# A change to a kernel

A Trainium2 kernel in Tile. Each change is traced through the code before it is run; then its result is given, and at the end why.

## The inputs

From the reference program:

~~~python
D_MODEL = 1024
BATCH = 1
SEQ = 512
DEPTH = 2
CHUNK = 64
LEFT_CHUNKS = 8
BAND = (LEFT_CHUNKS + 1) * CHUNK
HEAD_DIM = 64
N_HEADS_A = 8
N_HEADS_C = 8
WIDTH_A = N_HEADS_A * HEAD_DIM
WIDTH_C = N_HEADS_C * HEAD_DIM
POOL_WINDOWS = (2, 4, 8, 16)
N_POOL_GROUPS = 4
POOL_GROUP_DIM = 128
WIDTH_B = N_POOL_GROUPS * POOL_GROUP_DIM
REL_CLIP = 128
N_REL = 2 * REL_CLIP + 1
N_BRANCHES = 3
D_FF = 2816
Q_BLOCK = 128
N_MOD = 9
EPS = 1e-6
NEG_INF = -1e30
SPLIT_SIZES = (WIDTH_A, WIDTH_A, WIDTH_A, WIDTH_B, WIDTH_C, WIDTH_C, WIDTH_C, N_HEADS_C, N_BRANCHES * D_MODEL)
D_IN = sum(SPLIT_SIZES)
SPLIT_POINTS = tuple(int(p) for p in np.cumsum(SPLIT_SIZES)[:-1])
kernel_name = "hybrid_chunk_causal_encoder"
_drawn_inputs = setup_inputs
def setup_inputs(seed: int = 0) -> dict:
    key = jax.random.key(seed)
    ks = jax.random.split(key, 18)
    nrm = lambda k, shape, s: jax.random.normal(k, shape, jnp.float32) * s
    return {
        "x": nrm(ks[0], (BATCH, SEQ, D_MODEL), 1.0),
        "c": nrm(ks[1], (BATCH, D_MODEL), 1.0),
        "w_ada": nrm(ks[2], (DEPTH, D_MODEL, N_MOD * D_MODEL), 0.5 * D_MODEL ** -0.5),
        "b_ada": nrm(ks[3], (DEPTH, N_MOD * D_MODEL), 0.02),
        "norm_gain": 1.0 + nrm(ks[4], (DEPTH, 3, D_MODEL), 0.05),
        "ffn_w_gate": nrm(ks[5], (DEPTH, 2, D_MODEL, D_FF), D_MODEL ** -0.5),
        "ffn_w_up": nrm(ks[6], (DEPTH, 2, D_MODEL, D_FF), D_MODEL ** -0.5),
        "ffn_w_down": nrm(ks[7], (DEPTH, 2, D_FF, D_MODEL), D_FF ** -0.5),
        "w_in": nrm(ks[8], (DEPTH, D_MODEL, D_IN), D_MODEL ** -0.5),
        "qk_gain": 1.0 + nrm(ks[9], (DEPTH, 4, HEAD_DIM), 0.05),
        "rel_bias": nrm(ks[10], (DEPTH, N_HEADS_A, N_REL), 0.5),
        "forget_bias": 1.0 + 3.0 * jax.random.uniform(ks[11], (DEPTH, N_HEADS_C), jnp.float32),
        "w_pool": nrm(ks[12], (DEPTH, N_POOL_GROUPS, POOL_GROUP_DIM, POOL_GROUP_DIM), POOL_GROUP_DIM ** -0.5),
        "pool_scale": 1.0 + nrm(ks[13], (DEPTH, WIDTH_B), 0.05),
        "w_branch": nrm(ks[14], (DEPTH, N_BRANCHES, WIDTH_A, D_MODEL), WIDTH_A ** -0.5),
        "w_out": nrm(ks[15], (DEPTH, D_MODEL, D_MODEL), D_MODEL ** -0.5),
    }
def setup_inputs(seed=0):
    import zlib
    import numpy as np
    out = dict(_drawn_inputs(seed))
    spreads = {}
    factors = {'norm_gain': 2.765, 'qk_gain': 8.0, 'rel_bias': 4.331, 'pool_scale': 5.154}
    for name, (base, spread) in spreads.items():
        noise = np.random.default_rng([zlib.crc32(name.encode()), seed]).standard_normal(out[name].shape)
        drawn = base * np.exp(spread * noise) if base else spread * noise
        out[name] = __import__('jax').numpy.asarray(drawn.astype(out[name].dtype))
    for name, factor in factors.items():
        out[name] = (out[name] * factor).astype(out[name].dtype)
    return out
~~~

## The kernel

This version passes the check below.

~~~python
import contextlib
import numpy as np
import concourse.bass as bass
import concourse.tile as tile
from concourse import mybir
from concourse.masks import make_identity
F32 = mybir.dt.float32
F32R = mybir.dt.float32r
I32 = mybir.dt.int32
AF = mybir.ActivationFunctionType
ALU = mybir.AluOpType
AX = mybir.AxisListType
P = 128
T = 512
D = 1024
KD = D // P
FF = 2816
KF = FF // P
L = 2
H = 8
HD = 64
NT = T // P
EPS = 1e-6
NEG = -1e30
BIG = 3.0e38
WINDOWS = (2, 4, 8, 16)
FVOFF = (0, 128, 384, 768)
FVLEN = 1280
def encoder_kernel(tc, xT, c, w_ada, b_ada, gains, w_gate, w_up, w_down, w_qkv, w_f, w_ubg,
                   qk_gain, rel, fbias, w_pool, pool_scale, w_branch, w_out, inv_cnt, w_first, out):
    nc = tc.nc
    pools = []
    def open_pool(**kw):
        p = tc.tile_pool(**kw)
        pools.append(p)
        return p.__enter__()
    cp = open_pool(name="consts", bufs=1)
    sb = open_pool(name="sb", bufs=1)
    ps = open_pool(name="ps", bufs=4, space=bass.MemoryType.PSUM)
    dr = open_pool(name="dr", bufs=1, space=bass.MemoryType.DRAM)
    mm = nc.tensor.matmul
    uid = [0]
    def nm(s):
        uid[0] += 1
        return f"{s}_{uid[0]}"
    def st(shape, dt, tag, bufs):
        return sb.tile(shape, dt, tag=tag, bufs=bufs, name=nm(tag))
    def acc(shape=(P, T)):
        return ps.tile(list(shape), F32, tag="acc", bufs=4, name=nm("acc"))
    def mmt(shape=(P, T)):
        return ps.tile(list(shape), F32, tag="mm", bufs=4, name=nm("mm"))
    def blk(tag, dt=F32R):
        bufs = {"xv": 4, "v2": 4, "k": 4, "qy": 9}[tag]
        return st([P, 2, T], dt, tag, bufs)
    def t1(cols=T):
        return st([P, cols], F32, "t1", 2)
    def t2(cols=T):
        return st([P, cols], F32, "t2", 3)
    pe = [0.0]
    tasks = []
    polling = [False]
    class Task:
        def __init__(self, due, fn):
            self.due, self.fn = due, fn
        def run(self):
            fn, self.fn = self.fn, None
            if fn is not None:
                fn()
    def later(delay, fn):
        t = Task(pe[0] + delay, fn)
        tasks.append(t)
        return t
    def poll(everything=False):
        if polling[0]:
            return
        polling[0] = True
        while True:
            ready = [t for t in tasks if t.fn is None or everything or t.due <= pe[0]]
            if not ready:
                break
            t = min(ready, key=lambda z: z.due)
            tasks.remove(t)
            t.run()
        polling[0] = False
    def triple(o, lh, ll, rh, rl, start, stop):
        poll()
        mm(o, lh, rh, start=start, stop=False)
        mm(o, lh, rl, start=False, stop=False)
        mm(o, ll, rh, start=False, stop=stop)
        pe[0] += 3.0 * max(o.shape[-1], 256) / T
    x_blocks = []
    for b in range(4):
        xb = blk("xv", F32)
        nc.sync.dma_start(xb, xT[:, 2 * b:2 * b + 2, :])
        x_blocks.append(xb)
    silc = cp.tile([P, D], F32, name="silc")
    crow = st([1, D], F32, "strip", 2)
    nc.scalar.dma_start(crow, c)
    nc.scalar.activation(crow, crow, AF.Silu)
    badac = cp.tile([P, L, 9, KD], F32, name="badac")
    nc.scalar.dma_start(badac, b_ada)
    gainc = cp.tile([P, L, 3, KD], F32, name="gainc")
    nc.scalar.dma_start(gainc, gains)
    qkgc = cp.tile([P, L, 4], F32, name="qkgc")
    nc.scalar.dma_start(qkgc, qk_gain)
    psc = cp.tile([P, L, 4], F32, name="psc")
    nc.scalar.dma_start(psc, pool_scale)
    fbc = cp.tile([H, L], F32, name="fbc")
    nc.scalar.dma_start(fbc, fbias)
    icnt = cp.tile([P, 4, 16], F32, name="icnt")
    nc.scalar.dma_start(icnt, inv_cnt)
    ident = cp.tile([P, P], F32, name="ident")
    make_identity(nc, ident)
    ones = cp.tile([P, P], F32, name="ones")
    nc.vector.memset(ones, 1.0)
    for i in range(2):
        pc = mmt()
        mm(pc, ones[0:1, :], crow[:, i * T:(i + 1) * T], start=True, stop=True)
        nc.vector.tensor_copy(silc[:, i * T:(i + 1) * T], pc)
    cmask = cp.tile([P, P], F32, name="cmask")
    nc.gpsimd.memset(cmask, 0.0)
    nc.gpsimd.affine_select(cmask, cmask, pattern=[[-1, P]], base=0, channel_multiplier=1,
                            compare_op=ALU.is_ge, fill=NEG)
    qg8 = cp.tile([P, L, 4], F32, name="qg8")
    nc.vector.tensor_scalar(qg8, qkgc, HD ** -0.5, None, op0=ALU.mult)
    hhi = cp.tile([P, KD, T], F32R, name="hhi")
    hlo = cp.tile([P, KD, T], F32R, name="hlo")
    x_dram = dr.tile([4, P, 2 * T], F32, name="x_dram")
    fv_dram = [dr.tile([H, FVLEN], F32, name=f"fv_dram{l}") for l in range(L)]
    modc = cp.tile([P, L, 9, KD], F32, name="modc")
    apre = cp.tile([P, L, 3, KD], F32, name="apre")
    def mod_step(l, j, d, tag="raw"):
        raw = st([P, D], F32, tag, 2 if tag != "raw" else 3)
        nc.sync.dma_start(raw, w_ada[l, j, d])
        m = modc[:, l, j, d:d + 1]
        nc.vector.tensor_tensor_reduce(out=raw, in0=raw, in1=silc, scale=1.0, scalar=badac[:, l, j, d:d + 1],
                                       op0=ALU.mult, op1=ALU.add, accum_out=m)
        s, kind = divmod(j, 3)
        if kind == 1:
            g = gainc[:, l, s, d:d + 1]
            nc.vector.scalar_tensor_tensor(apre[:, l, s, d:d + 1], m, 1.0, g, op0=ALU.add, op1=ALU.mult)
        if kind == 2:
            nc.vector.tensor_scalar(m, m, 0.5, None, op0=ALU.mult)
    mod_queue = [(l, j, d) for l in range(L) for j in range(9) for d in range(KD)][16:]
    mod_ptr = [0]
    mod_credit = [0.0]
    def mod_pop():
        if mod_ptr[0] < len(mod_queue):
            mod_step(*mod_queue[mod_ptr[0]])
            mod_ptr[0] += 1
    def mod_need(l, j):
        while mod_ptr[0] < min(len(mod_queue), (l * 9 + j + 1) * 8 - 16):
            mod_pop()
    MOD_RATE = 0.75
    in_ffn = [True]
    lo_share = [0, 0]
    gate = {}
    quiet = [0]
    @contextlib.contextmanager
    def behind(engine):
        if engine in gate:
            with tc.issue_after(gate[engine]):
                yield
        else:
            yield
    def wchunk(src, shape, side=True, spare=None, lo_eng=None):
        if lo_eng is None:
            lo_share[1] += 1
            lo_eng = nc.gpsimd if lo_share[0] and lo_share[1] % lo_share[0] == 0 else nc.vector
        if quiet[0] > 0:
            quiet[0] -= 1
            if quiet[0] == 0:
                gate.clear()
        elif side and in_ffn[0]:
            mod_credit[0] += MOD_RATE
            while mod_credit[0] >= 1.0:
                mod_credit[0] -= 1.0
                mod_pop()
        raw = st([P] + list(shape), F32, "raw", 3)
        nc.sync.dma_start(raw, src)
        if spare == "ptb":
            both = st([P, 2] + list(shape), F32R, "ptb", 2)
            hi, lo = both[:, 0], both[:, 1]
        elif spare == "strip":
            hi = st([P] + list(shape), F32R, "strip", 2)
            lo = st([P] + list(shape), F32R, "strip", 2)
        else:
            hi = st([P] + list(shape), F32R, "whi", 3)
            lo = st([P] + list(shape), F32R, "wlo", 3)
        with behind("scalar"):
            nc.scalar.copy(hi, raw)
        with behind("vector"):
            lo_eng.tensor_tensor(lo, raw, hi.bitcast(F32), op=ALU.subtract)
        return hi, lo
    def rsqrt(v, n):
        jt = st([P, n], I32, "nt_j", 2)
        nc.vector.tensor_scalar(jt, v.bitcast(I32), -0.5, 1597463007.0, op0=ALU.mult, op1=ALU.add)
        y = jt.bitcast(F32)
        for _ in range(3):
            q = st([P, n], F32, "nt_q", 1)
            u = st([P, n], F32, "nt_u", 1)
            z = st([P, n], F32, "nt_z", 2)
            nc.vector.tensor_tensor(q, y, y, op=ALU.mult)
            nc.vector.scalar_tensor_tensor(u, q, -0.5, v, op0=ALU.mult, op1=ALU.mult)
            nc.vector.scalar_tensor_tensor(z, u, 1.5, y, op0=ALU.add, op1=ALU.mult)
            y = z
        return y
    def xd(d):
        return x_blocks[d // 2][:, d % 2, :]
    HALF = T // 2
    class Norm:
        def __init__(self, l, s, xtag):
            self.l, self.s, self.xtag = l, s, xtag
            self.ssum = st([P, T], F32, "ssum", 1)
            self.xa = [None] * 4
            self.work = [None, None]
            self.state = [0, 0]
        def sq(self, d, hs):
            cols = slice(0, T) if hs is None else slice(hs * HALF, (hs + 1) * HALF)
            x = xd(d)[:, cols]
            n = cols.stop - cols.start
            if d == 0:
                nc.scalar.activation(self.ssum[:, cols], x, AF.Square)
            elif d < KD - 1:
                q = t1(T)[:, :n]
                nc.scalar.activation(q, x, AF.Square)
                nc.gpsimd.tensor_tensor(self.ssum[:, cols], self.ssum[:, cols], q, op=ALU.add)
            else:
                self.work[hs] = st([P, 1024], F32, "pta", 2)
                w = self.work[hs][:, :HALF]
                nc.scalar.activation(w, x, AF.Square)
                nc.vector.tensor_tensor(w, w, self.ssum[:, cols], op=ALU.add)
            if d % 2 == 0 and self.xa[d // 2] is None:
                self.xa[d // 2] = blk(self.xtag, F32)
            nc.scalar.activation(self.xa[d // 2][:, d % 2, cols], x, AF.Identity, scale=apre[:, self.l, self.s, d:d + 1])
        def front(self, hs, bank):
            if self.state[hs] > 0:
                return
            self.state[hs] = 1
            w = self.work[hs]
            pv = bank((P, 2))
            for t in range(2):
                mm(pv[:, t:t + 1], w[:, t * P:(t + 1) * P], ones[:, 0:1], start=True, stop=True)
            v = st([P, 2], F32, "nt_v", 2)
            nc.vector.tensor_scalar(v, pv, 1.0 / D, EPS, op0=ALU.mult, op1=ALU.add)
            r = rsqrt(v, 2)
            for t in range(2):
                nc.vector.tensor_scalar(w[:, HALF + t * P:HALF + (t + 1) * P], ident, r[:, t:t + 1], None, op0=ALU.mult)
        def back(self, hs, bank):
            if self.state[hs] > 1:
                return
            self.front(hs, bank)
            self.state[hs] = 2
            w = self.work[hs]
            rb = bank((P, HALF))
            mm(rb, ones, w[:, HALF:2 * HALF], start=True, stop=True)
            rbs = w[:, 2 * HALF:3 * HALF]
            nc.scalar.copy(rbs, rb)
            cols = slice(hs * HALF, (hs + 1) * HALF)
            for d in range(KD):
                b = modc[:, self.l, 3 * self.s, d:d + 1]
                t = self.xa[d // 2][:, d % 2, cols]
                if d in ON_DVE:
                    nc.vector.tensor_tensor(t, rb, t, op=ALU.mult)
                else:
                    nc.gpsimd.tensor_tensor(t, rbs, t, op=ALU.mult)
                hi = hhi[:, d, cols]
                a_ins = nc.scalar.activation(hi, t, AF.Identity, bias=b)
                v_ins = nc.vector.scalar_tensor_tensor(hlo[:, d, cols], t, b, hi.bitcast(F32),
                                                       op0=ALU.add, op1=ALU.subtract)
            gate["scalar"], gate["vector"] = a_ins.ins, v_ins.ins
    def split_to(hi, lo, src):
        nc.scalar.copy(hi, src)
        nc.vector.tensor_tensor(lo, src, hi.bitcast(F32), op=ALU.subtract)
    def k_outer(chunk_src, nch, lhs_rhs, before_last=None):
        if before_last is None:
            parts, nheld = [(None, slice(0, T), [acc() for _ in range(4)])], 2
        else:
            parts = [(hs, slice(hs * HALF, (hs + 1) * HALF), [b((P, HALF)) for _ in range(4)])
                     for hs, b in enumerate((mmt, acc))]
            nheld = 3
        def go(part, j, chunks):
            _, cols, accs = part
            for c, hi, lo in chunks:
                for kk in range(2):
                    a, b, x, y = lhs_rhs(hi[:, kk, :], lo[:, kk, :], 2 * c + kk, j)
                    triple(accs[j], a, b, x[:, cols], y[:, cols], start=(c == 0 and kk == 0),
                           stop=(c == nch - 1 and kk == 1))
        held = []
        for c in range(nch):
            if before_last is not None:
                quiet[0] = 2
            hi, lo = wchunk(chunk_src(c), (2, T))
            if c < nch - nheld:
                for part in parts:
                    for j in range(4):
                        go(part, j, [(c, hi, lo)])
            else:
                held.append((c, hi, lo))
        if before_last is not None:
            quiet[0] = 8
            before_last()
        for part in parts:
            for j in range(4):
                go(part, j, held[:-2])
            for j in range(4):
                go(part, j, held[-2:])
                yield j, part[0], part[2][j]
    def residual_tail(d, hs, acc_j, gate, nxt):
        cols = slice(0, T) if hs is None else slice(hs * HALF, (hs + 1) * HALF)
        x = xd(d)[:, cols]
        nc.vector.scalar_tensor_tensor(x, acc_j, gate, x, op0=ALU.mult, op1=ALU.add)
        if nxt is not None:
            nxt.norm.sq(d, hs)
            if d == KD - 1 and hs == 0:
                later(FRONT, lambda: nxt.norm.front(0, mmt))
                later(BACK, lambda: nxt.norm.back(0, mmt))
    FRONT, BACK, FRONT1, BACK1 = 8, 22, 16, 28
    ON_DVE = (0, 3, 6)
    class Ffn:
        def __init__(self, l, s):
            self.l, self.s, self.ms = l, s, 2 * s
            self.norm = None
        def gate_up(self, which, n, **kw):
            return wchunk((w_gate, w_up)[which][self.l, self.s, n], (KD, P), **kw)
        def prefetch(self, xtag):
            mod_need(self.l, 3 * self.ms + 1)
            self.norm = Norm(self.l, self.ms, xtag)
        def prefetch_weights(self):
            self.pre = [self.gate_up(0, 0, spare="ptb"), self.gate_up(1, 0, spare="ptb"), self.gate_up(0, 1, spare="strip")]
        def unit(self, o, w, cols=slice(0, T), ks=range(KD)):
            for k in ks:
                triple(o[:, cols], w[0][:, k, :], w[1][:, k, :], hhi[:, k, cols], hlo[:, k, cols],
                       k == 0, k == KD - 1)
        def act(self, n, pg, pu):
            sg = t1(T)
            nc.scalar.activation(sg, pg, AF.Silu)
            pr = t2(T)
            nc.vector.tensor_tensor(pr, pu, sg, op=ALU.mult)
            a = blk("qy" if n < 8 else "k")
            split_to(a[:, 0, :], a[:, 1, :], pr)
            return a
        def run(self, nxt):
            l, s, ms = self.l, self.s, self.ms
            in_ffn[0] = True
            for part, (f0, nf) in enumerate(((0, 12), (12, 10))):
                acts = []
                n = 0
                if part == 0 and self.norm is None:
                    acts = self.start()
                    n = 3
                elif part == 0:
                    g0, u0, g1 = self.pre
                    pg, pu, pg1 = mmt(), mmt(), mmt()
                    for hs in range(2):
                        self.norm.back(hs, acc if hs else mmt)
                        cols = slice(hs * HALF, (hs + 1) * HALF)
                        if hs == 0:
                            later(FRONT1, lambda: self.norm.front(1, acc))
                            later(BACK1, lambda: self.norm.back(1, acc))
                        for k in range(KD):
                            self.unit(pg, g0, cols, (k,))
                            self.unit(pu, u0, cols, (k,))
                        self.unit(pg1, g1, cols)
                    u1 = self.gate_up(1, 1)
                    acts.append(self.act(0, pg, pu))
                    pu1 = mmt()
                    self.unit(pu1, u1)
                    acts.append(self.act(1, pg1, pu1))
                    n = 2
                while n < nf:
                    g = self.gate_up(0, f0 + n)
                    u = self.gate_up(1, f0 + n)
                    pg, pu = mmt(), mmt()
                    self.unit(pg, g)
                    self.unit(pu, u)
                    acts.append(self.act(n, pg, pu))
                    n += 1
                mod_need(l, 3 * ms + 2)
                for c0 in (0, T):
                    def src(c):
                        r0 = (f0 + 2 * c) * P
                        return w_down[l, s, r0:r0 + 2 * P, c0:c0 + T].rearrange("(k p) c -> p k c", p=P)
                    def ops(hi, lo, kt, j):
                        return (hi[:, j * P:(j + 1) * P], lo[:, j * P:(j + 1) * P],
                                acts[kt][:, 0, :], acts[kt][:, 1, :])
                    last = part == 1
                    if last and c0 == 0 and nxt is not None:
                        nxt.prefetch("v2")
                    split = last and c0 > 0
                    hook = None
                    if split:
                        hook = nxt.prefetch_weights if nxt is not None else (lambda: None)
                    for j, hs, o in k_outer(src, nf // 2, ops, hook):
                        d = c0 // P + j
                        residual_tail(d, hs, o, modc[:, l, 3 * ms + 2, d:d + 1], nxt if last else None)
                        if last and nxt is None:
                            cols = slice(0, T) if hs is None else slice(hs * HALF, (hs + 1) * HALF)
                            nc.sync.dma_start(out[:, d, cols], xd(d)[:, cols])
        def start(self):
            l = self.l
            ssum = st([P, T], F32, "ssum", 1)
            for d in range(KD):
                if d == 0:
                    nc.scalar.activation(ssum, xd(0), AF.Square)
                else:
                    sq = t1(T)
                    nc.scalar.activation(sq, xd(d), AF.Square)
                    nc.vector.tensor_tensor(ssum, ssum, sq, op=ALU.add)
            pv = mmt((P, NT))
            for t in range(NT):
                mm(pv[:, t:t + 1], ssum[:, t * P:(t + 1) * P], ones[:, 0:1], start=True, stop=True)
            v = st([P, NT], F32, "nt_v4", 1)
            nc.vector.tensor_scalar(v, pv, 1.0 / D, EPS, op0=ALU.mult, op1=ALU.add)
            r = rsqrt(v, NT)
            dg = st([P, NT, P], F32, "ssum", 1)
            for t in range(NT):
                if t % 2:
                    nc.scalar.activation(dg[:, t, :], ident, AF.Copy, scale=r[:, t:t + 1])
                else:
                    gate["vector"] = nc.vector.tensor_scalar(dg[:, t, :], ident, r[:, t:t + 1], None, op0=ALU.mult).ins
            rb = mmt()
            mm(rb, ones, dg.rearrange("p a b -> p (a b)"), start=True, stop=True)
            pgs = [(acc(), acc()), (acc(), acc()), (mmt(), mmt())]
            def h(d):
                with behind("vector"):
                    for j in range(2):
                        mod_step(l, j, d, ("ptb", "pta", "strip")[(2 * d + j) % 3])
                t = t1(T)
                nc.vector.tensor_tensor(t, rb, xd(d), op=ALU.mult)
                a, b = apre[:, l, 0, d:d + 1], modc[:, l, 0, d:d + 1]
                nc.scalar.activation(hhi[:, d, :], t, AF.Identity, scale=a, bias=b)
                nc.scalar.activation(t, t, AF.Identity, scale=a, bias=b)
                nc.vector.tensor_tensor(hlo[:, d, :], t, hhi[:, d, :].bitcast(F32), op=ALU.subtract)
            def product(d, w):
                for n in range(3):
                    for which in range(2):
                        i = 3 * which + n
                        triple(pgs[n][which], w[0][:, i, :], w[1][:, i, :], hhi[:, d, :], hlo[:, d, :],
                               d == 0, d == KD - 1)
            for d in range(KD):
                h(d)
                product(d, wchunk(w_first[d], (6, P), side=False, lo_eng=nc.gpsimd))
            gate.clear()
            return [self.act(n, *pgs[n]) for n in range(3)]
    def qkv_chunk(l, col, c, **kw):
        return wchunk(w_qkv[l, 2 * c * P:(2 * c + 2) * P, col * T:(col + 1) * T]
                      .rearrange("(k p) c -> p k c", p=P), (2, T), **kw)
    def proj(l, col, evac, pre=None, norm=None):
        accs = [acc() for _ in range(NT)]
        def three(t, k, hi, lo):
            tk = slice(t * P, (t + 1) * P)
            triple2(accs[t], hhi[:, k, tk], hlo[:, k, tk], hi, lo, k == 0, k == KD - 1)
        if norm is not None:
            first = pre[:2]
            for hs in range(2):
                norm.back(hs, mmt)
                if hs == 0:
                    later(FRONT1, lambda: norm.front(1, mmt))
                    later(BACK1, lambda: norm.back(1, mmt))
                for k in range(4):
                    hi, lo = first[k // 2]
                    for t in (2 * hs, 2 * hs + 1):
                        three(t, k, hi[:, k % 2, :], lo[:, k % 2, :])
        else:
            for c in range(2):
                hi, lo = qkv_chunk(l, col, c)
                for kk in range(2):
                    for t in range(NT):
                        three(t, 2 * c + kk, hi[:, kk, :], lo[:, kk, :])
                        yield
        held = [pre[2] if pre else qkv_chunk(l, col, 2), qkv_chunk(l, col, 3)]
        for t in range(NT):
            for c, (hi, lo) in enumerate(held):
                for kk in range(2):
                    three(t, 4 + 2 * c + kk, hi[:, kk, :], lo[:, kk, :])
                    yield
            evac(t, accs[t])
    def triple2(o, lh, ll, rh, rl, start, stop):
        triple(o, lh, ll, rh, rl, start, stop)
    def proj_v(l, col, tag, res):
        vt = [None] * NT
        def evac(t, a):
            b = st([P, H, 2, HD], F32R, tag, 4)
            a3 = a.rearrange("p (h d) -> p h d", h=H)
            for odd in range(2):
                hi, lo = b[:, odd::2, odd, :], b[:, odd::2, 1 - odd, :]
                split_to(hi, lo, a3[:, odd::2, :])
            vt[t] = b
        yield from proj(l, col, evac)
        res.extend(vt)
    def proj_qk(l, col, gcol, tag, res, pre=None, norm=None):
        qn = st([P, NT, T], F32, "ptb", 2)
        ss = st([P, NT, H], F32, "qss", 1)
        def evac(t, a):
            nc.scalar.copy(qn[:, t, :], a)
            sq = t2(T)
            nc.gpsimd.tensor_tensor(sq, qn[:, t, :], qn[:, t, :], op=ALU.mult)
            nc.vector.tensor_reduce(ss[:, t, :], sq.rearrange("p (h d) -> p h d", h=H), axis=AX.X, op=ALU.add)
        yield from proj(l, col, evac, pre, norm)
        v = st([P, NT * H], F32, "nt_v32", 2)
        nc.vector.tensor_scalar(v, ss.rearrange("p t h -> p (t h)"), 1.0 / HD, EPS, op0=ALU.mult, op1=ALU.add)
        r = rsqrt(v, NT * H)
        for t in range(NT):
            q3 = qn[:, t, :].rearrange("p (h d) -> p h d", h=H)
            eng = nc.vector if t % 2 else nc.gpsimd
            eng.tensor_tensor(q3, q3, r[:, t * H:(t + 1) * H].unsqueeze(2).to_broadcast([P, H, HD]), op=ALU.mult)
        def turn(p):
            pt = mmt()
            for t in range(NT):
                nc.tensor.transpose(pt[:, t * P:(t + 1) * P], qn[:, t, p * P:(p + 1) * P], ident)
            pe[0] += 2.2
            b = blk(tag)
            nc.scalar.activation(b[:, 0, :], pt, AF.Identity, scale=gcol)
            nc.vector.scalar_tensor_tensor(b[:, 1, :], pt, gcol, b[:, 0, :].bitcast(F32),
                                           op0=ALU.mult, op1=ALU.subtract)
            res.append(b)
        for p in range(4):
            turns.append(later(52 + 8 * p, lambda p=p: turn(p)))
    turns = []
    def finish_turns():
        for t in turns:
            t.run()
        turns.clear()
    def forget(l):
        raw = st([P, KD, H], F32, "wf", 1)
        nc.sync.dma_start(raw, w_f[l])
        f2 = st([P, KD, 40], F32R, "ssum", 1)
        nc.gpsimd.memset(f2.bitcast(F32), 0.0)
        split_to(f2[:, :, :H], f2[:, :, 32:32 + H], raw)
        pf = mmt()
        for k in range(KD):
            poll()
            mm(pf[:40, :], f2[:, k, :], hhi[:, k, :], start=(k == 0), stop=False)
            mm(pf[:40, :], f2[:, k, :], hlo[:, k, :], start=False, stop=(k == KD - 1))
            pe[0] += 2.0
        z = t1(T)[:H, :]
        nc.scalar.copy(z, pf[32:32 + H, :])
        nc.vector.scalar_tensor_tensor(z, pf[:H, :], fbc[:, l:l + 1], z, op0=ALU.add, op1=ALU.add)
        a = t2(T)[:H, :]
        nc.vector.scalar_tensor_tensor(a, z, -1.0, z, op0=ALU.mult, op1=ALU.min)
        nc.scalar.activation(a, a, AF.Exp)
        nc.vector.tensor_scalar(a, a, 1.0, None, op0=ALU.add)
        nc.scalar.activation(a, a, AF.Ln)
        nc.vector.scalar_tensor_tensor(z, z, 0.0, a, op0=ALU.min, op1=ALU.subtract)
        cum = t2(T)[:H, :]
        nc.vector.tensor_tensor_scan(cum, z, z, 0.0, op0=ALU.add, op1=ALU.bypass)
        fv = st([P, FVLEN], F32, "strip", 2)
        for i in range(NT):
            n = (i + 1) * P
            nc.vector.tensor_scalar(fv[:H, FVOFF[i]:FVOFF[i] + n], cum[:, :n], -1.0, cum[:, i * P:i * P + 1],
                                    op0=ALU.mult, op1=ALU.add)
        nc.sync.dma_start(fv_dram[l], fv[:H, :])
        yield
    def strip_a(l, h):
        s = st([P, FVLEN], F32, "strip", 2)
        nc.sync.dma_start(s[:, :T], rel[l, h])
        nc.gpsimd.memset(s[0:64, T - 64:T], NEG)
        return [s[:, T - (i + 1) * P:T] for i in range(NT)]
    def strip_c(l, h):
        s = st([P, FVLEN], F32, "strip", 2)
        nc.sync.dma_start(s, fv_dram[l][h:h + 1, :].broadcast_to([P, FVLEN]))
        for i in range(NT):
            dg = s[:, FVOFF[i] + i * P:FVOFF[i] + (i + 1) * P]
            nc.gpsimd.tensor_tensor(dg, dg, cmask, op=ALU.add)
        return [s[:, FVOFF[i]:FVOFF[i] + (i + 1) * P] for i in range(NT)]
    def attention(qs, ks, vs, strip, ys, filler, budget):
        open_pt = {}
        def logits(h, i, strips):
            p, off = divmod(h, 2)
            rows = slice(off * HD, off * HD + HD)
            q, k = qs[p], ks[p]
            n = (i + 1) * P
            s = mmt()
            qh = q[rows, 0, i * P:(i + 1) * P]
            ql = q[rows, 1, i * P:(i + 1) * P]
            mm(s[:, :n], qh, k[rows, 0, :n], start=True, stop=False)
            mm(s[:, :n], qh, k[rows, 1, :n], start=False, stop=False)
            mm(s[:, :n], ql, k[rows, 0, :n], start=False, stop=True)
            lg = t1(T)[:, :n]
            mx = st([P, 1], F32, "mx", 4)
            nc.vector.tensor_tensor_reduce(out=lg, in0=s[:, :n], in1=strips[i], scale=-1.0, scalar=BIG,
                                           op0=ALU.add, op1=ALU.min, accum_out=mx)
            pr = t2(T)[:, :n]
            sm = st([P, 1], F32, "sm", 4)
            nc.scalar.activation(pr, lg, AF.Exp, bias=mx, scale=-1.0, accum_out=sm)
            rs = st([P, 1], F32, "rs", 4)
            nc.vector.reciprocal(rs, sm)
            nc.vector.tensor_scalar(pr, pr, rs, None, op0=ALU.mult)
            pe[0] += 0.75 * (i + 1.5)
            later(LAG_T, lambda: turn(h, i, pr))
        def turn(h, i, pr):
            half, c = divmod(i, 2)
            nj = 2 * half + 2
            if c == 0:
                open_pt[h] = st([P, 2, nj, 256], F32R, "ptb" if half else "pta", 2)
            pt = open_pt[h]
            tp = mmt()
            for j in range(i + 1):
                nc.tensor.transpose(tp[:, j * P:(j + 1) * P], pr[:, j * P:(j + 1) * P], ident)
            tv = tp[:, :(i + 1) * P].rearrange("p (j q) -> p j q", q=P)
            dh = pt[:, 0, :i + 1, c * P:(c + 1) * P]
            dl = pt[:, 1, :i + 1, c * P:(c + 1) * P]
            nc.scalar.copy(dh, tv)
            nc.vector.tensor_tensor(dl, tv, dh.bitcast(F32), op=ALU.subtract)
            pe[0] += 0.55 * (i + 1)
            if c == 1:
                later(LAG_V, lambda: weigh(h, half, pt))
        def weigh(h, half, pt):
            p, off = divmod(h, 2)
            rows = slice(off * HD, off * HD + HD)
            other = slice(HD - off * HD, 2 * HD - off * HD)
            if off == 0 and half == 0:
                ys.append(blk("qy"))
            y = ys[p]
            o = mmt((P, HALF))
            nj = 2 * half + 2
            for j in range(nj):
                q0 = P if j == nj - 1 else 0
                v2 = vs[j][:, h, :, :].rearrange("p a d -> p (a d)")
                mm(o[:, q0:], v2, pt[:, 0, j, q0:], start=(j == 0), stop=False)
                mm(o[:, q0:], v2, pt[:, 1, j, q0:], start=False, stop=(j == nj - 1))
            cols = slice(half * HALF, (half + 1) * HALF)
            yl = t1(T)[:, :HALF]
            nc.scalar.copy(yl[rows, :], o[other, :])
            nc.vector.tensor_tensor(yl[rows, :], o[rows, :], yl[rows, :], op=ALU.add)
            split_to(y[rows, 0, cols], y[rows, 1, cols], yl[rows, :])
            pe[0] += 1.0 * nj
        for h in range(H):
            strips = strip(h)
            for i in range(NT):
                logits(h, i, strips)
                poll()
                goal = pe[0] + budget
                while filler is not None and pe[0] < goal:
                    if next(filler, "end") == "end":
                        filler = None
                poll()
        if filler is not None:
            for _ in filler:
                pass
    LAG_T, LAG_V = 24, 14
    def pool_front(l, g):
        w = WINDOWS[g]
        hi, lo = wchunk(w_ubg[l, g], (KD, P))
        pu = acc()
        for k in range(KD):
            triple(pu, hi[:, k, :], lo[:, k, :], hhi[:, k, :], hlo[:, k, :], k == 0, k == KD - 1)
        u = st([P, T + 16], F32, "pta", 2)
        nc.gpsimd.memset(u[:, :16], 0.0)
        nc.scalar.copy(u[:, 16:], pu)
        cur = u
        step = 1
        while step < w:
            nx = st([P, T + 16], F32, "strip", 2)
            nc.gpsimd.memset(nx[:, :16], 0.0)
            nc.gpsimd.tensor_tensor(nx[:, 16:], cur[:, 16:], cur[:, 16 - step:T + 16 - step], op=ALU.add)
            cur = nx
            step *= 2
        hd = st([P, 16], F32, "hd", 1)
        nc.vector.tensor_tensor(hd, cur[:, 16:32], icnt[:, g, :], op=ALU.mult)
        df = st([P, T], F32, "ssum", 1)
        nc.vector.scalar_tensor_tensor(df[:, 16:], cur[:, 32:], 1.0 / w, u[:, 32:], op0=ALU.mult, op1=ALU.subtract)
        nc.vector.tensor_tensor(df[:, :16], hd, u[:, 16:32], op=ALU.subtract)
        b = st([P, 2, T], F32R, "ptb", 2)
        split_to(b[:, 0, :], b[:, 1, :], df)
        return b
    def pool_back(l, g, b, wp, ys):
        py = acc()
        triple(py, wp[0][:, g, :], wp[1][:, g, :], b[:, 0, :], b[:, 1, :], True, True)
        y = blk("qy")
        sc = psc[:, l, g:g + 1]
        nc.scalar.activation(y[:, 0, :], py, AF.Identity, scale=sc)
        nc.vector.scalar_tensor_tensor(y[:, 1, :], py, sc, y[:, 0, :].bitcast(F32), op0=ALU.mult, op1=ALU.subtract)
        ys.append(y)
    def wpool_load(l):
        raw = st([P, 4, P], F32, "t1", 2)
        nc.sync.dma_start(raw, w_pool[l].rearrange("g c e -> c g e"))
        w = st([P, 2, 4, P], F32R, "pta", 2)
        split_to(w[:, 0], w[:, 1], raw)
        return w[:, 0], w[:, 1]
    def merge_units(l, n, ys, put):
        wb = [None]
        for d in range(KD):
            if d % 2 == 0:
                wb[0] = wchunk(w_branch[l, n, d:d + 2].rearrange("a p k c -> p a k c"), (2, 4, P))
            bh, bl = wb[0]
            gh, gl = wchunk(w_ubg[l, 4 + n * KD + d], (KD, P))
            pg = acc()
            for k in range(KD):
                triple(pg, gh[:, k, :], gl[:, k, :], hhi[:, k, :], hlo[:, k, :], k == 0, k == KD - 1)
                yield
            th = t1(T)
            nc.scalar.activation(th, pg, AF.Tanh, scale=0.5)
            pb = acc()
            for k in range(4):
                triple(pb, bh[:, d % 2, k, :], bl[:, d % 2, k, :], ys[k][:, 0, :], ys[k][:, 1, :], k == 0, k == 3)
                yield
            put(d, pb, th)
    def drain(*gens):
        for it in gens:
            for _ in it:
                pass
    class Mixer:
        def __init__(self, l):
            self.l = l
        def prefetch(self, xtag):
            mod_need(self.l, 4)
            self.norm = Norm(self.l, 1, xtag)
        def prefetch_weights(self):
            self.pre = [qkv_chunk(self.l, 0, c, spare=t) for c, t in enumerate(("ptb", "ptb", "strip"))]
        def run(self, nxt):
            l = self.l
            in_ffn[0] = False
            for b in range(4):
                nc.sync.dma_start(x_dram[b], x_blocks[b].rearrange("p a t -> p (a t)"))
            g = qkgc[:, l, :]
            g8 = qg8[:, l, :]
            qa, ka, va, qc, kc, vc = [], [], [], [], [], []
            ya, yb, yc = [], [], []
            drain(proj_qk(l, 0, g8[:, 0:1], "qy", qa, self.pre, self.norm),
                  proj_qk(l, 1, g[:, 1:2], "k", ka), proj_v(l, 2, "xv", va))
            finish_turns()
            def fill_a():
                yield from proj_v(l, 5, "v2", vc)
                yield from forget(l)
                yield from proj_qk(l, 3, g8[:, 2:3], "qy", qc)
                yield from proj_qk(l, 4, g[:, 3:4], "k", kc)
            lo_share[0] = LO_SHARE
            attention(qa, ka, va, lambda h: strip_a(l, h), ya, fill_a(), FILL_A)
            poll(True)
            finish_turns()
            m = []
            def put_a(d, pb, th):
                if d % 2 == 0:
                    m.append(blk("xv", F32))
                nc.vector.scalar_tensor_tensor(m[d // 2][:, d % 2, :], th, 1.0, pb, op0=ALU.add, op1=ALU.mult)
            def put_c(d, pb, th):
                md = m[d // 2][:, d % 2, :]
                tmp = t2(T)
                nc.vector.scalar_tensor_tensor(tmp, th, 1.0, pb, op0=ALU.add, op1=ALU.mult)
                nc.gpsimd.tensor_tensor(md, md, tmp, op=ALU.add)
            mh = []
            def put_b(d, pb, th):
                put_c(d, pb, th)
                b = blk("v2" if d < 4 else "k")
                split_to(b[:, 0, :], b[:, 1, :], m[d // 2][:, d % 2, :])
                mh.append(b)
            ubs = {}
            def fill_c():
                yield from merge_units(l, 0, ya, put_a)
            attention(qc, kc, vc, lambda h: strip_c(l, h), yc, fill_c(), FILL_C)
            lo_share[0] = 0
            wp = wpool_load(l)
            mc = merge_units(l, 2, yc, put_c)
            for gi in range(4):
                b = pool_front(l, gi)
                if gi == 3:
                    poll(True)
                later(46, lambda gi=gi, b=b: pool_back(l, gi, b, wp, yb))
            drain(mc)
            poll(True)
            mb = merge_units(l, 1, yb, put_b)
            drain(mb)
            for b in range(4):
                xb = blk("xv", F32)
                nc.sync.dma_start(xb, x_dram[b].rearrange("p (a t) -> p a t", a=2))
                x_blocks[b] = xb
            mod_need(l, 5)
            for c0 in (0, T):
                def src(c):
                    return w_out[l, 2 * c * P:(2 * c + 2) * P, c0:c0 + T].rearrange("(k p) c -> p k c", p=P)
                def ops(hi, lo, kt, j):
                    return (hi[:, j * P:(j + 1) * P], lo[:, j * P:(j + 1) * P], mh[kt][:, 0, :], mh[kt][:, 1, :])
                if c0 == 0:
                    nxt.prefetch("qy")
                for j, hs, o in k_outer(src, 4, ops, nxt.prefetch_weights if c0 else None):
                    d = c0 // P + j
                    residual_tail(d, hs, o, modc[:, l, 5, d:d + 1], nxt)
    FILL_A, FILL_C = 9.5, 9.0
    LO_SHARE = 2
    phases = []
    for l in range(L):
        phases += [Ffn(l, 0), Mixer(l), Ffn(l, 1)]
    for i, ph in enumerate(phases):
        ph.run(phases[i + 1] if i + 1 < len(phases) else None)
    poll(True)
    for p in reversed(pools):
        p.__exit__(None, None, None)
_NAMES = ["xT", "c", "w_ada", "b_ada", "gains", "w_gate", "w_up", "w_down", "w_qkv", "w_f", "w_ubg",
          "qk_gain", "rel", "fbias", "w_pool", "pool_scale", "w_branch", "w_out", "inv_cnt", "w_first"]
def _layout(i):
    a = {k: np.asarray(v) for k, v in i.items()}
    r = {}
    r["xT"] = a["x"][0].T.reshape(KD, P, T).transpose(1, 0, 2)
    r["c"] = a["c"]
    r["w_ada"] = a["w_ada"].transpose(0, 2, 1).reshape(L, 9, KD, P, D)
    r["b_ada"] = a["b_ada"].reshape(L, 9, KD, P).transpose(3, 0, 1, 2)
    r["gains"] = a["norm_gain"].reshape(L, 3, KD, P).transpose(3, 0, 1, 2)
    tiles = lambda w: w.reshape(w.shape[:-2] + (KD, P, w.shape[-1] // P, P))
    r["w_gate"] = tiles(a["ffn_w_gate"]).transpose(0, 1, 4, 3, 2, 5)
    r["w_up"] = tiles(a["ffn_w_up"]).transpose(0, 1, 4, 3, 2, 5)
    r["w_down"] = a["ffn_w_down"]
    w = a["w_in"]
    r["w_qkv"] = np.concatenate([w[:, :, :3 * T], w[:, :, 4 * T:7 * T]], axis=2)
    r["w_f"] = w[:, :, 7 * T:7 * T + H].reshape(L, KD, P, H).transpose(0, 2, 1, 3)
    ubg = np.concatenate([w[:, :, 3 * T:4 * T], w[:, :, 7 * T + H:]], axis=2)
    r["w_ubg"] = tiles(ubg).transpose(0, 3, 2, 1, 4)
    r["qk_gain"] = np.concatenate([a["qk_gain"]] * 2, axis=2).transpose(2, 0, 1)
    dist = np.arange(P)[:, None] + (T - P) - np.arange(T)[None, :]
    r["rel"] = a["rel_bias"][:, :, np.clip(dist, -128, 128) + 128]
    r["fbias"] = a["forget_bias"].T
    r["w_pool"] = a["w_pool"]
    r["pool_scale"] = a["pool_scale"].reshape(L, 4, P).transpose(2, 0, 1)
    r["w_branch"] = a["w_branch"].reshape(L, 3, 4, P, KD, P).transpose(0, 1, 4, 3, 2, 5)
    r["w_out"] = a["w_out"]
    cnt = np.minimum(np.arange(16)[None, :] + 1, np.array(WINDOWS)[:, None])
    r["inv_cnt"] = np.broadcast_to((1.0 / cnt).astype(np.float32), (P, 4, 16))
    first = [a[n][0, 0, :, :3 * P] for n in ("ffn_w_gate", "ffn_w_up")]
    r["w_first"] = np.concatenate(first, axis=1).reshape(KD, P, 6, P)
    return [np.ascontiguousarray(r[n]) for n in _NAMES]
def kernel(**inputs):
    import concourse.bacc as _bacc
    import concourse.tile as _tile
    from concourse import mybir as _mybir
    from concourse.bass_utils import run_bass_kernel_spmd as _run
    nc = _bacc.Bacc("TRN2", target_bir_lowering=False, num_devices=1)
    arrays, args = {}, []
    for name, a in zip(_NAMES, _layout(inputs)):
        arrays[f"in_{name}_dram"] = a
        args.append(nc.dram_tensor(f"in_{name}_dram", a.shape, _mybir.dt.from_np(a.dtype), kind="ExternalInput").ap())
    args.append(nc.dram_tensor("out_0_dram", (P, KD, T), _mybir.dt.from_np(np.dtype("float32")),
                               kind="ExternalOutput").ap())
    with _tile.TileContext(nc) as tc:
        encoder_kernel(tc, *args)
    r = _run(nc, [arrays], core_ids=[0])
    o = r.results[0]["out_0_dram"]
    return np.ascontiguousarray(o.transpose(1, 0, 2).reshape(D, T).T).reshape(1, T, D)
~~~

## The check

Each version is built for the chip and then run in the instruction-level simulator with its race detector on. The run must end, and the outputs must be finite and agree with the reference within bounds. A version can fail by a data race, a semaphore race, a deadlock, NaN or inf, wrong values, a read of memory that it has not written, or a refusal by the build. The simulator fills memory that was never written with NaN and refuses most reads of bytes that still belong to an earlier tile. Tile gives a tile its slot at its first write; tiles of one tag take their slots in the order in which the code first writes them, while other ready work may be reordered; a deadlock over slots is found when the kernel is built.

## Change 1, to the kernel above

~~~diff
--- before.py
+++ after.py
@@ -93,10 +93,13 @@
         xb = blk("xv", F32)
         nc.sync.dma_start(xb, xT[:, 2 * b:2 * b + 2, :])
         x_blocks.append(xb)
-    silc = cp.tile([P, D], F32, name="silc")
-    crow = st([1, D], F32, "strip", 2)
+    silc = [st([P, D], F32, "ql", 2)]
+    sil_dram = dr.tile([1, D], F32, name="sil_dram")
+    crow = st([1, D], F32, "pta", 2)
     nc.scalar.dma_start(crow, c)
     nc.scalar.activation(crow, crow, AF.Silu)
+    nc.scalar.dma_start(sil_dram, crow)
+    crows = []
     badac = cp.tile([P, L, 9, KD], F32, name="badac")
     nc.scalar.dma_start(badac, b_ada)
     gainc = cp.tile([P, L, 3, KD], F32, name="gainc")
@@ -116,7 +119,7 @@
     for i in range(2):
         pc = mmt()
         mm(pc, ones[0:1, :], crow[:, i * T:(i + 1) * T], start=True, stop=True)
-        nc.vector.tensor_copy(silc[:, i * T:(i + 1) * T], pc)
+        crows.append(pc)
     cmask = cp.tile([P, P], F32, name="cmask")
     nc.gpsimd.memset(cmask, 0.0)
     nc.gpsimd.affine_select(cmask, cmask, pattern=[[-1, P]], base=0, channel_multiplier=1,
@@ -133,7 +136,7 @@
         raw = st([P, D], F32, tag, 2 if tag != "raw" else 3)
         nc.sync.dma_start(raw, w_ada[l, j, d])
         m = modc[:, l, j, d:d + 1]
-        nc.vector.tensor_tensor_reduce(out=raw, in0=raw, in1=silc, scale=1.0, scalar=badac[:, l, j, d:d + 1],
+        nc.vector.tensor_tensor_reduce(out=raw, in0=raw, in1=silc[0], scale=1.0, scalar=badac[:, l, j, d:d + 1],
                                        op0=ALU.mult, op1=ALU.add, accum_out=m)
         s, kind = divmod(j, 3)
         if kind == 1:
@@ -181,9 +184,9 @@
         if spare == "ptb":
             both = st([P, 2] + list(shape), F32R, "ptb", 2)
             hi, lo = both[:, 0], both[:, 1]
-        elif spare == "strip":
-            hi = st([P] + list(shape), F32R, "strip", 2)
-            lo = st([P] + list(shape), F32R, "strip", 2)
+        elif spare == "pta":
+            hi = st([P] + list(shape), F32R, "pta", 2)
+            lo = st([P] + list(shape), F32R, "pta", 2)
         else:
             hi = st([P] + list(shape), F32R, "whi", 3)
             lo = st([P] + list(shape), F32R, "wlo", 3)
@@ -226,7 +229,7 @@
                 nc.scalar.activation(q, x, AF.Square)
                 nc.gpsimd.tensor_tensor(self.ssum[:, cols], self.ssum[:, cols], q, op=ALU.add)
             else:
-                self.work[hs] = st([P, 1024], F32, "pta", 2)
+                self.work[hs] = st([P, 3 * HALF], F32, "strip", 2)
                 w = self.work[hs][:, :HALF]
                 nc.scalar.activation(w, x, AF.Square)
                 nc.vector.tensor_tensor(w, w, self.ssum[:, cols], op=ALU.add)
@@ -327,7 +330,7 @@
             mod_need(self.l, 3 * self.ms + 1)
             self.norm = Norm(self.l, self.ms, xtag)
         def prefetch_weights(self):
-            self.pre = [self.gate_up(0, 0, spare="ptb"), self.gate_up(1, 0, spare="ptb"), self.gate_up(0, 1, spare="strip")]
+            self.pre = [self.gate_up(0, 0, spare="ptb"), self.gate_up(1, 0, spare="ptb"), self.gate_up(0, 1, spare="pta")]
         def unit(self, o, w, cols=slice(0, T), ks=range(KD)):
             for k in ks:
                 triple(o[:, cols], w[0][:, k, :], w[1][:, k, :], hhi[:, k, cols], hlo[:, k, cols],
@@ -404,12 +407,14 @@
                 if d == 0:
                     nc.scalar.activation(ssum, xd(0), AF.Square)
                 else:
-                    sq = t1(T)
+                    sq = (t1 if d % 2 else t2)(T)
                     nc.scalar.activation(sq, xd(d), AF.Square)
                     nc.vector.tensor_tensor(ssum, ssum, sq, op=ALU.add)
             pv = mmt((P, NT))
             for t in range(NT):
                 mm(pv[:, t:t + 1], ssum[:, t * P:(t + 1) * P], ones[:, 0:1], start=True, stop=True)
+            for i in range(2):
+                nc.scalar.copy(silc[0][:, i * T:(i + 1) * T], crows[i])
             v = st([P, NT], F32, "nt_v4", 1)
             nc.vector.tensor_scalar(v, pv, 1.0 / D, EPS, op0=ALU.mult, op1=ALU.add)
             r = rsqrt(v, NT)
@@ -425,7 +430,7 @@
             def h(d):
                 with behind("vector"):
                     for j in range(2):
-                        mod_step(l, j, d, ("ptb", "pta", "strip")[(2 * d + j) % 3])
+                        mod_step(l, j, d, ("ptb", "pta")[j])
                 t = t1(T)
                 nc.vector.tensor_tensor(t, rb, xd(d), op=ALU.mult)
                 a, b = apre[:, l, 0, d:d + 1], modc[:, l, 0, d:d + 1]
@@ -490,6 +495,8 @@
         yield from proj(l, col, evac)
         res.extend(vt)
     def proj_qk(l, col, gcol, tag, res, pre=None, norm=None):
+        is_q = tag == "qy"
+        lows = []
         qn = st([P, NT, T], F32, "ptb", 2)
         ss = st([P, NT, H], F32, "qss", 1)
         def evac(t, a):
@@ -511,10 +518,20 @@
                 nc.tensor.transpose(pt[:, t * P:(t + 1) * P], qn[:, t, p * P:(p + 1) * P], ident)
             pe[0] += 2.2
             b = blk(tag)
-            nc.scalar.activation(b[:, 0, :], pt, AF.Identity, scale=gcol)
-            nc.vector.scalar_tensor_tensor(b[:, 1, :], pt, gcol, b[:, 0, :].bitcast(F32),
-                                           op0=ALU.mult, op1=ALU.subtract)
-            res.append(b)
+            first, second = slice(0, HD), slice(HD, P)
+            for odd, (own, other) in enumerate(((first, second), (second, first))):
+                dst = b[:, odd, :]
+                gc = gcol[own, :]
+                nc.scalar.activation(dst[own, :], pt[own, :], AF.Identity, scale=gc)
+                low = dst[other, :]
+                if is_q:
+                    nc.scalar.activation(low, pt[own, :], AF.Identity, scale=gc)
+                    if p % 2 == 0 and odd == 0:
+                        lows.append(st([P, 2, T], F32R, "ql", 2))
+                    low = lows[p // 2][own, p % 2, :]
+                nc.vector.scalar_tensor_tensor(low, pt[own, :], gc, dst[own, :].bitcast(F32),
+                                               op0=ALU.mult, op1=ALU.subtract)
+            res.append((b, lows[p // 2][:, p % 2, :]) if is_q else b)
         for p in range(4):
             turns.append(later(52 + 8 * p, lambda p=p: turn(p)))
     turns = []
@@ -545,38 +562,41 @@
         nc.vector.scalar_tensor_tensor(z, z, 0.0, a, op0=ALU.min, op1=ALU.subtract)
         cum = t2(T)[:H, :]
         nc.vector.tensor_tensor_scan(cum, z, z, 0.0, op0=ALU.add, op1=ALU.bypass)
-        fv = st([P, FVLEN], F32, "strip", 2)
+        fv = st([H, 768], F32, "strip", 2)
+        fz = st([H, T], F32, "ssum", 1)
         for i in range(NT):
             n = (i + 1) * P
-            nc.vector.tensor_scalar(fv[:H, FVOFF[i]:FVOFF[i] + n], cum[:, :n], -1.0, cum[:, i * P:i * P + 1],
-                                    op0=ALU.mult, op1=ALU.add)
-        nc.sync.dma_start(fv_dram[l], fv[:H, :])
+            o = fv[:, FVOFF[i]:FVOFF[i] + n] if i < 3 else fz
+            nc.vector.tensor_scalar(o, cum[:, :n], -1.0, cum[:, i * P:i * P + 1], op0=ALU.mult, op1=ALU.add)
+        nc.sync.dma_start(fv_dram[l][:, :768], fv)
+        nc.sync.dma_start(fv_dram[l][:, 768:], fz)
         yield
     def strip_a(l, h):
-        s = st([P, FVLEN], F32, "strip", 2)
+        s = st([P, 768], F32, "strip", 2)
         nc.sync.dma_start(s[:, :T], rel[l, h])
         nc.gpsimd.memset(s[0:64, T - 64:T], NEG)
         return [s[:, T - (i + 1) * P:T] for i in range(NT)]
     def strip_c(l, h):
-        s = st([P, FVLEN], F32, "strip", 2)
-        nc.sync.dma_start(s, fv_dram[l][h:h + 1, :].broadcast_to([P, FVLEN]))
+        s = st([P, 768], F32, "strip", 2)
+        nc.sync.dma_start(s, fv_dram[l][h:h + 1, :768].broadcast_to([P, 768]))
+        z = st([P, T], F32, "ssum", 1)
+        nc.sync.dma_start(z, fv_dram[l][h:h + 1, 768:].broadcast_to([P, T]))
+        r = [s[:, FVOFF[i]:FVOFF[i] + (i + 1) * P] for i in range(3)] + [z]
         for i in range(NT):
-            dg = s[:, FVOFF[i] + i * P:FVOFF[i] + (i + 1) * P]
+            dg = r[i][:, i * P:(i + 1) * P]
             nc.gpsimd.tensor_tensor(dg, dg, cmask, op=ALU.add)
-        return [s[:, FVOFF[i]:FVOFF[i] + (i + 1) * P] for i in range(NT)]
+        return r
     def attention(qs, ks, vs, strip, ys, filler, budget):
         open_pt = {}
         def logits(h, i, strips):
             p, off = divmod(h, 2)
             rows = slice(off * HD, off * HD + HD)
-            q, k = qs[p], ks[p]
+            (q, ql), k = qs[p], ks[p]
+            odd = h % 2
             n = (i + 1) * P
             s = mmt()
-            qh = q[rows, 0, i * P:(i + 1) * P]
-            ql = q[rows, 1, i * P:(i + 1) * P]
-            mm(s[:, :n], qh, k[rows, 0, :n], start=True, stop=False)
-            mm(s[:, :n], qh, k[rows, 1, :n], start=False, stop=False)
-            mm(s[:, :n], ql, k[rows, 0, :n], start=False, stop=True)
+            mm(s[:, :n], q[:, odd, i * P:(i + 1) * P], k[:, odd, :n], start=True, stop=False)
+            mm(s[:, :n], ql[rows, i * P:(i + 1) * P], k[rows, odd, :n], start=False, stop=True)
             lg = t1(T)[:, :n]
             mx = st([P, 1], F32, "mx", 4)
             nc.vector.tensor_tensor_reduce(out=lg, in0=s[:, :n], in1=strips[i], scale=-1.0, scalar=BIG,
@@ -587,7 +607,7 @@
             rs = st([P, 1], F32, "rs", 4)
             nc.vector.reciprocal(rs, sm)
             nc.vector.tensor_scalar(pr, pr, rs, None, op0=ALU.mult)
-            pe[0] += 0.75 * (i + 1.5)
+            pe[0] += 0.5 * (i + 1.5)
             later(LAG_T, lambda: turn(h, i, pr))
         def turn(h, i, pr):
             half, c = divmod(i, 2)
@@ -708,7 +728,7 @@
             mod_need(self.l, 4)
             self.norm = Norm(self.l, 1, xtag)
         def prefetch_weights(self):
-            self.pre = [qkv_chunk(self.l, 0, c, spare=t) for c, t in enumerate(("ptb", "ptb", "strip"))]
+            self.pre = [qkv_chunk(self.l, 0, c, spare=t) for c, t in enumerate(("ptb", "ptb", "pta"))]
         def run(self, nxt):
             l = self.l
             in_ffn[0] = False
@@ -750,6 +770,10 @@
             def fill_c():
                 yield from merge_units(l, 0, ya, put_a)
             attention(qc, kc, vc, lambda h: strip_c(l, h), yc, fill_c(), FILL_C)
+            poll(True)
+            if l + 1 < L:
+                silc[0] = st([P, D], F32, "ql", 2)
+                nc.sync.dma_start(silc[0], sil_dram.broadcast_to([P, D]))
             lo_share[0] = 0
             wp = wpool_load(l)
             mc = merge_units(l, 2, yc, put_c)
~~~

### Trace

1. The diff, in order.
- `silc` leaves `cp` and becomes `silc[0]`, a tile of tag "ql", bufs 2. `crow` moves to "pta". `sil_dram` is a new DRAM tile, and the two broadcast products stay in PSUM tag "mm" as `crows`.
- `mod_step` reads `silc[0]`.
- The spare pair for prefetched weights moves from "strip" to "pta". `Norm.work` moves from "pta" to "strip", with 768 columns.
- `start()` alternates t1/t2, copies `crows` into `silc[0]`, and puts its raw chunks in "ptb"/"pta".
- `turn` in `proj_qk` packs high and low halves over 128 partitions. For q it adds two "ql" tiles, `lows`.
- `forget`, `strip_a` and `strip_c` use 768-column strips, and `forget` and `strip_c` an "ssum" tile besides.
- `logits` uses two matmuls, and its `pe` cost is lower.
- `Mixer.run` adds `poll(True)` after attention C. If `l + 1 < L` it reloads `silc[0]` from DRAM into "ql".

2. Space. Removed: 4096 bytes of `silc`, and 2 x (5120 - 3072) = 4096 of "strip". Added: 2 x 4096 for "ql". "pta" stays at 4096 a slot, since `crow`, the [8, 128] halves and `open_pt` are each 4096. The net is 0 bytes.

3. Start. Do `crows` block the four "mm" slots? Two are held and `pv` takes a third. The copies to `silc[0]` need only ACT and free both before `pgs` takes two "mm" tiles. `silc[0]` is written by `nc.scalar.copy(silc[0]...` before the first `mod_step` in `h(0)`. `sil_dram` is written from `crow` after Silu and read in Mixer 0 through a tracked DRAM tile. Closed.

4. New logits arithmetic. For an even head, `q[:, 0]` holds q-high in both halves, and `k[:, 0]` holds k-high on 0-63 and k-low on 64-127. The product is qh·kh + qh·kl. For an odd head the halves are swapped on both sides. The second matmul uses `ql[rows]`, written at `lows[p // 2][own, p % 2, :]`, against `k[rows, odd]`, which is k-high. Both operands start at partition 0 or 64 alike. The three terms are complete.

5. Strips. `FVOFF` 0, 128, 384 with lengths 128, 256, 384 end at 768, and the fourth has 512 columns in `fz`/`z`. The two DRAM slices cover 0-1279. The diagonal of each is `[i*P, (i+1)*P)`. Shapes agree.

6. `Norm.work` uses columns 0-255, 256-511 and 512-767, so 768 are enough. Two halves take both "strip" slots. The next strip users are `strip_a` or `pool_front`, after the norm's last read. Closed by `norm.back` coming before them in `proj`.

7. "ql" has 2 slots. Order of first writes: silc, qa0, qa1, qc0, qc1 (Mixer 0), silc reload, qa0, qa1, qc0, qc1 (Mixer 1). Is the old `silc` dead when Mixer 0 needs both slots? `in_ffn[0] = False` stops pops in `wchunk`, and `mod_need(l, 5)` comes after the reload. In Mixer 0 the first silc is therefore released by its last reader in Ffn(0,0). qa0 and qa1 take the two slots.

8. Mixer 0, qc. The filler up to the end of the qc projection is 96 + 16 + 96 = 208 units, at 9.5-12 a logits slot, so about slot 19 of 32. The turns fall due 52, 60, 68 and 76 later at roughly 14 units a slot, so about slots 22-25. qc0 needs qa0, last read at h=3 (slot 15): free. qc1 needs qa1, last read at h=7. So the pt tiles of p=2 and p=3 stay in "mm" until slot 31. Two "mm" slots remain, and logits, turn and weigh each use one at a time. Other ready work may pass the waiting writes, so this proceeds.

9. Does the reload in Mixer 0 outlive Mixer 1's q tiles? There is no reload at l=1, so this needs all 128 queued mod steps traced before Mixer 1. Count the pops.
- Ffn(0,0): `start` chunks have `side=False`. Credited: 18 gate/up, 12 down, 20 gate/up, 5 down = 55. The five of the last half see `quiet[0] = 2`. 55 x 0.75 = 41.25, so 41 pops.
- Mixer 0: `mod_need(0,5)` asks 32. The prefetch of Ffn(0,1) calls `mod_need(0,7)`, 8*8-16 = 48, so the pointer is 48 and the credit .25.
- Ffn(0,1): `quiet[0] = 8`, three used by the prefetch, so five more chunks are uncredited (u1 and four). Credited: 16 + 12 + 20 + 5 = 53, 39.75 + .25 = 40. Pointer 88; forced needs of 56 and 72 add none.
- Ffn(1,0): 53 again, 39.75, so 39 pops. Pointer 127. `mod_need(1,2)` asks 80 and `mod_need(1,4)` asks 96.
The queue has 144 - 16 = 128 entries, so entry 127, `(1, 8, 7)`, is left.

10. Who pops it? In Mixer 1, `mod_need(1,5)` asks 104 and `mod_need(1,7)` asks 120: neither. The first credited chunk of Ffn(1,1) does, and it reads `silc[0]`, still the Mixer 0 reload. That tile holds a "ql" slot through the whole of Mixer 1.

11. Mixer 1 with one usable "ql" slot. qa0 takes it. qa1 waits for qa0, last read at h=3 of attention A. Two pt tiles of "mm" wait with it, and two slots let heads 0-3 run. Then qa1 takes the slot, last read at h=7.

12. Next, qc0 waits for qa1, so for logits of h=7. Its turns p=0 and p=1 hold their `pt` tiles, because `low` must be written from `pt[own, :]`. qc1 comes after qc0 in the tag, so p=2 and p=3 hold theirs too. All four turns are traced by about slot 25, before h=7 (slots 28-31). "mm" has four slots, given in code order: pt0-pt3 fill them. The later `s = mmt()` for h=7 cannot get one. That logits read is what would release qa1. The cycle is closed: qc0 → qa1 → logits h=7 → "mm" → pt0 → qc0. Reordering of ready work does not break it, as no member becomes ready.

13. Margin. Could the turns come after slot 31? That needs the qc projection to end some six slots later than estimated; `FILL_A = 9.5` with triples of 3.0 gives no such delay. The small `pe` cut in `logits` shifts little.

14. Weighing. Arithmetic, shapes, space and legality hold. The fault is the one mod step left over, which keeps the old silc tile alive over Mixer 1 and starves "ql". It is structural and independent of run-time timing, so the forecast is a slot deadlock, found at the build.

Verdict before the run: it deadlocks (chance of passing: 10 in 100).

### Result

The version deadlocked.

~~~text
DeadlockException: Deadlock detected!
Tile ssum_2964_15319 (needed by I-15320, InstDMACopy from kernel.py::583) is waiting for a slot of tag 'ssum' of pool 'sb' (bufs=1); all of that tag's slots are held by ssum_2926_15201.
Tile strip_2874_15021 (needed by I-15022, InstDMACopy from kernel.py::576) is waiting for a slot of tag 'strip' of pool 'sb' (bufs=2); all of that tag's slots are held by strip_2774_14658, strip_2829_14868.
Tile ql_2787_14706 (needed by I-14707, InstTensorScalarPtr from kernel.py::532) is waiting for a slot of tag 'ql' of pool 'sb' (bufs=2); all of that tag's slots are held by ql_1326_6149, ql_2484_13522.
Tile mm_2817_14815 (needed by I-14816, InstMatmult from kernel.py::620) is waiting for a slot of tag 'mm' of pool 'ps' (bufs=4); all of that tag's slots are held by mm_2785_14698, mm_2794_14729, mm_2800_14760, mm_2815_14803.
Tile whi_3067_15669 (needed by I-15671, InstTensorCopy from kernel.py::194) is waiting for a slot of tag 'whi' of pool 'sb' (bufs=3); all of that tag's slots are held by whi_2934_15221, whi_3016_15493, whi_3019_15499.
Tile acc_3021_15503 (needed by I-15521, InstMatmult from kernel.py::87) is waiting for a slot of tag 'acc' of pool 'ps' (bufs=4); all of that tag's slots are held by acc_2939_15231, acc_2955_15287, acc_2975_15345, acc_3006_15457.
Tile raw_3155_15977 (needed by I-15978, InstDMACopy from kernel.py::183) is waiting for a slot of tag 'raw' of pool 'sb' (bufs=3); all of that tag's slots are held by raw_3066_15667, raw_3108_15818, raw_3111_15824.
If the tiles on a line above must be live at the same time, raise bufs= for their tag or give some of them another tag.
  line 858, in kernel: with _tile.TileContext(nc) as tc:
~~~

## Trying a fix

Steps 9 to 12 found this fault. By order, `ql_1326_6149` is likely the reload kept by entry 127, `ql_2484_13522` likely `qa1`, and `ql_2787_14706` likely `qc0`. The four holders of "mm" block `mm_2817_14815`, the logits tile. The last modulation step must be traced before Mixer 1's q tiles.

~~~diff
--- before.py
+++ after.py
@@ -733,4 +733,6 @@
             l = self.l
             in_ffn[0] = False
+            if l + 1 == L:
+                mod_need(l, 8)
             for b in range(4):
                 nc.sync.dma_start(x_dram[b], x_blocks[b].rearrange("p a t -> p (a t)"))
~~~

`mod_need(1, 8)` asks for 128 entries, so entry 127 is traced at the start of Mixer 1 and both "ql" slots come free for `qa0` and `qa1`. Mixer 1 then has the slot order that Mixer 0 already got through. No space is added. The extra step takes one "raw" slot behind the three prefetched chunks, whose splits need nothing from it. The remaining risk is a value fault or a race that the build failure hid, which weighs little. Chance of passing: 88 in 100.

The patched version passed the check.

The run confirms that the patched version builds and passes; it was not run on a chip. The patch cures the fault and gives up one modulation step's place in Ffn(1,1). Two readings in the cause are off. "the logits tile" is false: line 620 is the `nc.tensor.transpose` of attention's `turn`. "must be traced before" is too strong: a tag of its own for the reload would also do, at 4096 bytes if they fit.

## Why change 1 failed

The deciding rule is the check's: tiles of one tag are first written in code order, and a slot comes free only after its tile's last reader. The left-over modulation step also writes a "raw" tile, which comes behind those of Mixer 1 in that tag, so the step cannot be moved ahead, and the `silc` reload that it reads keeps its slot right through that phase. Before the change `silc` had its own space in `cp`, so a modulation step left over until Ffn(1,1) took no slot from the q tiles.

On a chip. The build stops while the instructions are being ordered, so no program exists and nothing reaches a chip.

The trace in hindsight. The forecast was right, by the real cause. Steps 9-12 decided it: 41, 48, 88 and 127 recount correctly, and the message shows the held "ql" pair and four held "mm" slots.

Step 8 is off: "so about slots 22-25". `mm_2785` comes 11 names after `strip_2774`, which the order of the strips makes that of h=5, and `mm_2815` comes before `strip_2829`, so in Mixer 1 the turns likely fall within slots 20-23. Step 12 named the h=7 logits as the blocked product; the one that the message names is an attention transpose, earlier. The cycle is unchanged. Step 6 is incomplete in "The next strip users are `strip_a` or `pool_front`": after the norm that `Ffn.run` finishes, the next tile of that tag is the next norm's `work`, and `norm.back` comes before it there too. The patched version settles the doubts over space, strips and the packed logits as far as the check goes. No second fault showed.

To carry over. When a long-lived tile moves into a tag shared with other tiles, count its readers to the last one, including rate-driven queue entries, and check that none is issued after the phase that needs every slot.
